# A change to a kernel

A Trainium2 kernel in Tile. Each change is traced through the code before it is run; then its result is given, and at the end why.

## The inputs

From the reference program:

~~~python
D_MODEL = 1024
BATCH = 1
SEQ = 256
DEPTH = 1
D_MIX = D_MODEL
D_CONV = D_MIX // 2
CONV_GROUPS = 8
D_GLA = D_MIX - D_CONV
GLA_HEADS = 4
HEAD_V = D_GLA // GLA_HEADS
HEAD_K = HEAD_V // 2
D_GLA_K = GLA_HEADS * HEAD_K
GATE_RANK = 16
GATE_NORMALIZER = 16.0
CHUNK = 64
D_FF = 2816
CONV_WIDTH = 3
EPS = 1e-6
SPLIT_SIZES = (D_CONV, D_CONV, D_CONV,
               D_GLA_K, D_GLA_K, D_GLA, D_GLA,
               GATE_RANK, GATE_RANK)
D_IN = sum(SPLIT_SIZES)
QBLK = 128
P_DIM = 256
MLA_HEADS = 8
Q_LORA = 256
KV_LORA = 128
NOPE_D = 64
ROPE_D = 32
V_D = 64
ROPE_THETA = 10000.0
ML_HEADS = 4
ML_HD = 128
ML_W = ML_HEADS * ML_HD
CONV_K = 4
MIX_W = MLA_HEADS * V_D + ML_W
IN_W = Q_LORA + KV_LORA + ROPE_D + ML_W + ML_W + ML_HEADS + ML_HEADS
N_GROUPS = 4
EXPERTS_PER_GROUP = 8
N_EXPERTS = N_GROUPS * EXPERTS_PER_GROUP
TOP_K = 2
D_EXPERT = 256
MOE_BLK = 128
_drawn_inputs = setup_inputs
def setup_inputs(seed=0):
    out = dict(first_inputs(seed))
    for name, value in second_inputs(seed + 1).items():
        if name != "x":
            out[name + "_2"] = value
    return out
def setup_inputs(seed=0):
    import zlib
    import numpy as np
    out = dict(_drawn_inputs(seed))
    spreads = {}
    factors = {'gate_bias_fwd': 2.871,
     'gate_bias_bwd': 2.804,
     'q_norm_g_2': 8.0,
     'kv_norm_g_2': 7.984,
     'conv_b_2': 3.882,
     'b_igate_2': 64.0,
     'mh_norm_g_2': 13.791,
     'ml_skip_2': 24.863,
     'b_router_group_2': 64.0,
     'b_router_expert_2': 42.057,
     'norm_ple_g_2': 64.0,
     'norm_ffn_g_2': 6.189}
    for name, (base, spread) in spreads.items():
        noise = np.random.default_rng([zlib.crc32(name.encode()), seed]).standard_normal(out[name].shape)
        drawn = base * np.exp(spread * noise) if base else spread * noise
        out[name] = jnp.asarray(drawn.astype(out[name].dtype))
    for name, factor in factors.items():
        out[name] = (out[name] * factor).astype(out[name].dtype)
    return out
~~~

## The kernel

This version passes the check below. Parts that the changes do not touch are left out, as marked.

~~~python
import math
from contextlib import ExitStack
import numpy as np
import concourse.bass as bass
import concourse.tile as tile
from concourse import mybir
FT = mybir.dt.float32
FR = mybir.dt.float32r
BF = mybir.dt.bfloat16
I32 = mybir.dt.int32
U32 = mybir.dt.uint32
AF = mybir.ActivationFunctionType
OP = mybir.AluOpType
AX = mybir.AxisListType
PSUM = bass.MemoryType.PSUM
T = 256
D = 1024
KT = 8
FF = 22
EPS = 1e-6
LAG = 2
COLS = {}
def _col_layout():
    at = 0
# ... lines 25 to 51 left out
    def activation(self, out, in_, func, **kw):
        name = self.SETS.get(func)
        if name:
            self.table(name)
        i = self.eng.activation(out, in_, func, **kw)
        if name:
            if self.load is not None:
                self.order(i.ins, self.load)
            self.users.append(i.ins)
        return i
class Kern:
    def __init__(self, ctx, tc, I, out, dump=None):
        self.ctx, self.tc, self.I, self.out, self.dump = ctx, tc, I, out, dump
        self.nc = tc.nc
        self.V, self.A, self.PE, self.SP, self.G = self.nc.vector, Act(tc), self.nc.tensor, self.nc.sync, self.nc.gpsimd
    def col(self, name, i=0, rows=slice(None)):
        at, n = COLS[name]
        return self.cols[rows, at + i:at + i + 1]
    def copy_r(self, out, in_, scale=1.0):
        self.A.activation(out, in_, AF.Copy, scale=scale)
    def split(self, hl, src, scale=None):
        if scale is None:
            self.A.activation(hl[:, 0], src, AF.Copy)
            self.V.tensor_tensor(hl[:, 1], src, hl[:, 0].bitcast(FT), op=OP.subtract)
        else:
            self.A.activation(hl[:, 0], src, AF.Copy, scale=scale)
            self.V.scalar_tensor_tensor(hl[:, 1], src, scale, hl[:, 0].bitcast(FT), op0=OP.mult, op1=OP.subtract)
    def mm3(self, ps, wH, wL, xH, xL, first, last):
        mm = self.PE.matmul
        mm(ps, wH, xH, start=first, stop=False, skip_group_check=True)
        mm(ps, wH, xL, start=False, stop=False, skip_group_check=True)
        mm(ps, wL, xH, start=False, stop=last, skip_group_check=True)
    def mm(self, ps, lhsT, rhs, first=True, last=True):
        self.PE.matmul(ps, lhsT, rhs, start=first, stop=last, skip_group_check=True)
    def rsqrt(self, out, src):
        self.A.activation(out, src, AF.Ln, bias=self.epsc[:, 0:1])
        self.A.activation(out, out, AF.Exp, scale=-0.5)
    def acc(self, name="acc"):
        return self.pp.tile([128, 512], FT, name=name, tag="acc", bufs=4)
    def bank(self, name="mm"):
        return self.pp.tile([128, 512], FT, name=name, tag="mm", bufs=4)
# ... lines 93 to 102 left out
    def _load(self):
        j = self.n_load
        if j < len(self.pages):
            src, n = self.pages[j]
# ... lines 107 to 110 left out
    def _prep(self):
        u = self.n_prep
        pg, i = self.where[u]
        while pg not in self.raw_t:
            self._load()
        hl = self.wring.tile([128, 2, 1024], FR, name="hl", tag="hl", bufs=self.hl_bufs)
# ... lines 117 to 132 left out
    def strips(self, extra=None, bank=None):
        bank = bank or self.bank
        ps = [bank(), bank()]
# ... lines 136 to 154 left out
    def run(self):
        tc, nc, ctx = self.tc, self.nc, self.ctx
        self.const = ctx.enter_context(tc.tile_pool(name="const", bufs=1))
# ... lines 158 to 164 left out
        self.lp = ctx.enter_context(tc.tile_pool(name="long", bufs=1, reuse_waits="tile"))
        with tc.tile_pool(name="b1", bufs=1) as self.b1:
# ... lines 167 to 171 left out
        if self.dump in ("x1", "x2"):
# ... lines 173 to 177 left out
    def consts(self):
        nc, V, A, G = self.nc, self.V, self.A, self.G
        c = self.const
        jp = self.bm.tile([128, 128], I32, name="jp")
        G.iota(jp, pattern=[[1, 128]], base=0, channel_multiplier=-1)
        self.ident = c.tile([128, 128], FT, name="ident")
        V.tensor_scalar(self.ident, jp, 0, None, op0=OP.is_equal)
        self.ident1 = self.bm.tile([128, 128], FT, name="ident1")
        V.tensor_scalar(self.ident1, self.ident, 1.0, None, op0=OP.add)
        self.upper = c.tile([128, 128], I32, name="upper")
        V.tensor_scalar(self.upper, jp, 0, None, op0=OP.is_gt)
        self.ones = c.tile([128, 128], FT, name="ones")
        G.memset(self.ones, 1.0)
        self.onesh = c.tile([128, 128], FT, name="onesh")
        G.memset(self.onesh, 1.0 / 128)
    def mixer(self, bm_cm):
        nc, V, A, G, PE, SP = self.nc, self.V, self.A, self.G, self.PE, self.SP
        I, b1, c, bm = self.I, self.b1, self.const, self.bm
        mm, mm3, col = self.mm, self.mm3, self.col
# ... lines 197 to 214 left out
        xHL = self.lp.tile([128, 2, KT, T], FR, name="xHL", tag="hlA")
# ... lines 216 to 218 left out
        for kt in range(KT):
# ... lines 220 to 226 left out
        for kt in range(0, KT, 2):
# ... lines 228 to 241 left out
        for kt in range(KT):
# ... lines 243 to 250 left out
        V.scalar_tensor_tensor(q, pq, 0.125, rb_b2, op0=OP.mult, op1=OP.mult)
        V.tensor_tensor(k, pk, rb_b2, op=OP.mult)
        V.tensor_tensor(rb2, rb, rb, op=OP.mult)
# ... lines 254 to 262 left out
        for s in range(4):
            src = ppre[s // 2][:, (s % 2) * T:(s % 2 + 1) * T]
            A.activation(e[:, s], src, AF.Abs, bias=col("gate_bias", s))
            V.tensor_scalar(mn[:, s], src, col("gate_bias", s), 0.0, op0=OP.add, op1=OP.min)
        A.activation(e, e, AF.Exp, scale=-1.0)
        A.activation(e, e, AF.Ln, bias=self.epsc[:, 1:2])
# ... lines 269 to 274 left out
        for d, m in ((0, 63), (1, 64)):
            sl = cum[:, 2 * d:2 * d + 2]
# ... lines 277 to 281 left out
        A.activation(en, cmf, AF.Exp, scale=-1.0 / 16)
        A.activation(ep, cmf, AF.Exp, scale=1.0 / 16)
        A.activation(fac, fac, AF.Exp, scale=1.0 / 16)
# ... lines 285 to 289 left out
        for u in range(4):
            hl = self.take().rearrange("p a (k m) -> p a k m", k=2)
# ... lines 292 to 305 left out
        ps = [[self.acc() for r in range(2)] for d in range(2)]
        at = bm.tile([128, 2, 2, 2, 128], FT, name="at")
# ... lines 308 to 328 left out
        for g, pg in enumerate(self.strips()):
# ... lines 330 to 358 left out
        pc, pv_ = self.strips()
        gcr, u0 = cvt("gcr"), cvt("u")
        V.tensor_tensor(gcr, pc, rb2_b2, op=OP.mult)
        V.tensor_tensor(u0, pv_, gcr, op=OP.mult)
        po = [self.acc(), self.acc()]
# ... lines 364 to 366 left out
        for g in range(2):
# ... lines 368 to 374 left out
            sl = slice(2 * g, 2 * g + 2)
# ... lines 376 to 383 left out
        pb, pc = self.strips()
        conv_out(0, u0, pb)
        gcr, u1 = cvt("gcr"), cvt("u")
        V.tensor_tensor(gcr, pc, rb2_b2, op=OP.mult)
        pv_, pb = self.strips()
        V.tensor_tensor(u1, pv_, gcr, op=OP.mult)
        conv_out(2, u1, pb)
        acc = [self.acc() for _ in range(4)]
        order = (0, 1, 4, 5, 6, 7, 2, 3)
        for n, kt in enumerate(order[:6]):
# ... lines 394 to 397 left out
        xHL = self.lp.tile([128, 2, KT, T], FR, name="xHL2", tag="hlA")
# ... lines 399 to 402 left out
    def boundary(self, acc, xT, g_post, g_next, xHL):
        V, A, b1, mm, col = self.V, self.A, self.b1, self.mm, self.col
        sq = b1.tile([128, KT, T], FT, name="sqy", tag="w8", bufs=3)
        y = b1.tile([128, KT, T], FT, name="yg", tag="w8", bufs=3)
        ps = self.bank()
# ... lines 408 to 418 left out
        for b in range(4):
            sl = slice(2 * b, 2 * b + 2)
# ... lines 421 to 427 left out
        ps = self.bank()
        for kt in range(KT):
            self.mm(ps[:, 0:T], self.onesD, self.sq[:, kt], kt == 0, kt == KT - 1)
        self.rsqrt(out, ps[:, 0:T])
    def feed_forward(self):
        V, A, b1, mm, col, tc = self.V, self.A, self.b1, self.mm, self.col, self.tc
        ff_cm = tc.tile_pool(name="ff", bufs=1, reuse_waits="tile")
        ff = ff_cm.__enter__()
        self.b2c_cm = tc.tile_pool(name="b2c", bufs=1, side="right", reuse_waits="tile")
        self.b2c = self.b2c_cm.__enter__()
        r2 = b1.tile([128, T], FT, name="rn", tag="rp", bufs=2)
        acc = [self.acc() for _ in range(4)]
        NG = FF // 2
        aHL = {}
        for n in range(NG + 1):
            if n < NG:
                pg = self.strips()
# ... lines 445 to 449 left out
                for h in range(2):
                    V.tensor_tensor(w[:, 2 * h:2 * h + 2], pg[h], rb, op=OP.mult)
                    for s in range(2):
                        j = 2 * h + s
                        i = h * FF + 2 * n + s
                        A.activation(u[:, j], w[:, j], AF.Copy, scale=col("conv_ffn", 44 + i))
                        V.scalar_tensor_tensor(u[:, j, 1:], w[:, j, :-1], col("conv_ffn", i), u[:, j, 1:], op0=OP.mult,
                                               op1=OP.add)
                        V.scalar_tensor_tensor(u[:, j, :-1], w[:, j, 1:], col("conv_ffn", 88 + i), u[:, j, :-1],
# ... lines 459 to 462 left out
                aHL[n] = ff.tile([128, 2, 2, T], FR, name="aHL", tag="aHL", bufs=3)
                self.split(aHL[n], u[:, 2:4])
            if n:
                a = aHL.pop(n - 1)
                if n == NG:
                    self.rows_product(acc, [self.take(), self.take()], [a[:, :, 0], a[:, :, 1]], False, True)
                    self.pump()
                else:
                    for j in range(2):
                        self.rows_product(acc, [self.take()], [a[:, :, j]], n == 1 and j == 0, False)
                        self.pump()
            if n == 2:
                self.consts2(ff)
            if n == 4:
# ... lines 477 to 483 stand in the diff
        ff_cm.__exit__(None, None, None)
        if self.dump == "x2":
            self.SP.dma_start(self.out, self.x2T)
    def bcast_rows(self, ap, n, rows=128):
        return bass.AP(tensor=ap.tensor, offset=ap.offset, ap=[[0, rows], [1, n]])
    def consts2(self, ff):
        V, A, G, SP, c, b2c, I, col = self.V, self.A, self.G, self.SP, self.const, self.b2c, self.I, self.col
        self.w_m = b2c.tile([128, 3, 4, 128], FT, name="w_m")
        SP.dma_start(self.w_m, I["w_m"])
        self.wr = c.tile([128, KT, 36], FT, name="wr")
# ... lines 494 to 501 stand in the diff
        pi_ = ff.tile([128, T], I32, name="pos_i", tag="cv", bufs=3)
        G.dma_start(pi_[r], self.bcast_rows(I["pos"], T, 64))
        cs = self.cs = b2c.tile([128, T], FT, name="cs")
        G.memset(cs[0:64], 1.0)
        ang = ff.tile([128, T], FT, name="ang", tag="cv", bufs=3)
        kk = ff.tile([128, T], FT, name="kk", tag="cv", bufs=3)
        V.tensor_copy(ang[r], pi_[r])
        V.tensor_scalar(ang[r], ang[r], col("rope", 0, r), None, op0=OP.mult)
        V.tensor_scalar(kk[r], ang[r], 1.0 / (2 * math.pi), col("rope", 1, r), op0=OP.mult, op1=OP.add)
        V.tensor_scalar(kk[r], kk[r], 12582912.0, None, op0=OP.add)
# ... lines 512 to 514 left out
        V.tensor_scalar(ang[r], ang[r], col("rope", 2, r), 3.1415925, op0=OP.add, op1=OP.min)
        V.tensor_scalar(ang[r], ang[r], -3.1415925, None, op0=OP.max)
        A.activation(cs[r], ang[r], AF.Sin)
        V.tensor_scalar(cs[r], cs[r], col("rope", 3, r), None, op0=OP.mult)
        tri = self.tri = b2c.tile([128, 384], FT, name="tri")
        G.memset(tri, 0.0)
        for a0 in (0, 256):
            G.affine_select(out=tri[:, a0:a0 + 128], in_=tri[:, a0:a0 + 128], pattern=[[1, 128]], base=0,
                            channel_multiplier=-1, compare_op=OP.is_ge, fill=1e30)
        sel = self.sel = b2c.tile([128, 4, 128], FT, name="sel")
        G.memset(sel, 1.0)
        G.affine_select(out=sel, in_=sel, pattern=[[-1, 4], [0, 128]], base=-32, channel_multiplier=1,
                        compare_op=OP.is_equal, fill=0.0)
        rep = self.rep = b2c.tile([128, 64], FT, name="rep")
        for i in range(2):
            for j in range(2):
                V.tensor_copy(rep[64 + 32 * i:96 + 32 * i, 32 * j:32 * j + 32], self.ident[0:32, 0:32])
        mrow = self.mrow = b2c.tile([128, 128], BF, name="mrow")
        mcol = self.mcol = b2c.tile([128, 2, 512], BF, name="mcol")
        G.memset(mrow, 0.0)
        G.memset(mrow[0:1, 0:64], 1.0)
        G.memset(mcol, 0.0)
        G.memset(mcol[0:1, 0].rearrange("p (a k) -> p a k", a=4)[:, :, 64:128], -1e30)
        G.memset(mcol[0:1, 1].rearrange("p (a k) -> p a k", a=2)[:, :, 192:256], -1e30)
        self.rows = b2c.tile([128, 3, T], FT, name="rows")
        G.memset(self.rows, 0.0)
    def block2(self):
        tc, nc, c = self.tc, self.nc, self.const
        V, A, G, PE, SP, I = self.V, self.A, self.G, self.PE, self.SP, self.I
        mm, mm3, col = self.mm, self.mm3, self.col
        lp = self.lp
        b2_cm = tc.tile_pool(name="b2", bufs=1, reuse_waits="tile")
        b2 = b2_cm.__enter__()
        x2T, r3, cs = self.x2T, self.r3, self.cs
# ... lines 549 to 567 left out
        V.tensor_tensor(fz[g], pmi[g, 0], r3[g], op=OP.mult)
# ... lines 569 to 571 left out
        A.activation(fe[g], fz[g], AF.Abs, bias=col("gate_if", 1, g))
        A.activation(fe[g], fe[g], AF.Exp, scale=-1.0)
        A.activation(fe[g], fe[g], AF.Ln, bias=self.epsc[g, 1:2])
# ... lines 575 to 580 left out
        A.activation(rr, rr, AF.Exp, scale=-0.5)
# ... lines 582 to 588 left out
        V.tensor_tensor_scan(out=bb[g], data0=fz[g], data1=fe[g], initial=0.0, op0=OP.add, op1=OP.subtract)
        V.scalar_tensor_tensor(rows[g, 0], iz[g], col("gate_if", 0, g), bb[g], op0=OP.add, op1=OP.subtract)
        V.tensor_tensor_scan(out=rows[g, 1], data0=rows[g, 0], data1=rows[g, 0], initial=0.0, op0=OP.max, op1=OP.max)
        V.tensor_tensor(iz[g], bb[g], rows[g, 1], op=OP.add)
        A.activation(rows[g, 2], iz[g], AF.Exp, scale=-1.0)
# ... lines 594 to 600 left out
        for b, ps in enumerate(self.strips(bank=self.acc)):
# ... lines 602 to 608 left out
        for b, ps in enumerate(self.strips(bank=self.acc)):
            V.tensor_tensor(sz[:, 2 * b:2 * b + 2], ps, r3b, op=OP.mult)
        A.activation(sz, sz, AF.Silu)
        hl = self.take()
# ... lines 613 to 625 left out
        for u in range(2):
            hl = self.take().rearrange("p a (h k m) -> p a h k m", h=4, k=2)
# ... lines 628 to 639 left out
        def soft(t, h0):
            n = 4 if t == 0 else 2
            ks = 128 * (t + 1)
# ... lines 643 to 657 left out
        def attend(hp, p0, p1):
            po = self.acc()
# ... lines 660 to 716 left out
        def ml_out(hp):
# ... lines 718 to 755 left out
            for i in range(2):
                h = 2 * hp + i
                V.scalar_tensor_tensor(o[:, i], ps[:, i * T:(i + 1) * T], col("mh_norm", h), xc[:, h], op0=OP.mult,
                                       op1=OP.add)
            V.tensor_tensor(o, o, sz[:, 2 * hp:2 * hp + 2], op=OP.mult)
            self.split(yHL[:, :, 4 + 2 * hp:6 + 2 * hp], o)
# ... lines 762 to 777 left out
        self.ring = self.ctx.enter_context(tc.tile_pool(name="ring", bufs=1, reuse_waits="tile"))
        self.load_pages(2 + self.NR)
        acc = [[self.acc() for n in range(2)] for t in range(2)]
        for t in range(2):
            for kt in range(KT):
                mm(acc[t][kt // 4][:, (kt % 4) * 128:(kt % 4 + 1) * 128], x2T[:, kt, t * 128:(t + 1) * 128], self.ident,
                   kt % 4 == 0, False)
        for kts in [(kt,) for kt in range(5)] + [(5, 6, 7)]:
            hls = [self.take() for _ in kts]
            for t in range(2):
                ts = slice(t * 128, (t + 1) * 128)
                for n in range(2):
                    ns = slice(n * 512, (n + 1) * 512)
                    for hl, kt in zip(hls, kts):
                        mm3(acc[t][n], yHL[:, 0, kt, ts], yHL[:, 1, kt, ts], hl[:, 0, ns], hl[:, 1, ns], False,
                            kt == KT - 1)
            self.pump()
        self.x3_ps = acc
        self.b2c_cm.__exit__(None, None, None)
        self.wring_cm.__exit__(None, None, None)
        if self.dump == "x3":
            x3 = c.tile([128, 2, D], FT, name="x3", tag="c8")
            for t in range(2):
                for n in range(2):
                    V.tensor_copy(x3[:, t, n * 512:(n + 1) * 512], acc[t][n])
# ... lines 803 to 815 stand in the diff
                self.page2 = self.lp.tile([128, 2, 2048], dt, name="pg2", tag="hlB")
            t = self.page2[:, j]
            if dt != self.page2.dtype:
# ... lines 819 to 826 stand in the diff
    def load_pages(self, n):
        while self.todo and self.n_page < n:
            e, j = self.todo.pop(0)
            self.epages[e, j] = self.page(self.I["we"][3 * e + j])
    def rsqrt_col(self, pool, out, x, n):
        V = self.V
        yi = pool.tile([128, n], I32, name="rs_i", tag="rs_i", bufs=2)
        t = pool.tile([128, n], FT, name="rs_t", tag="rs_t", bufs=2)
        V.tensor_scalar(yi, x.bitcast(I32), 1, None, op0=OP.logical_shift_right)
        V.tensor_scalar(yi, yi, -1, 0x5f3759df, op0=OP.mult, op1=OP.add)
        y = yi.bitcast(FT)
        for i in range(3):
            V.tensor_tensor(t, y, y, op=OP.mult)
            V.scalar_tensor_tensor(t, t, -0.5, x, op0=OP.mult, op1=OP.mult)
            V.scalar_tensor_tensor(out, t, 1.5, y, op0=OP.add, op1=OP.mult)
            y = out
    def moe(self):
        tc, nc, c, lp = self.tc, self.nc, self.const, self.lp
        V, A, G, PE, SP, I = self.V, self.A, self.G, self.PE, self.SP, self.I
        mm, mm3, col = self.mm, self.mm3, self.col
        ctx = self.ctx
# ... lines 848 to 854 stand in the diff
        G.iota(ie, pattern=[[256, 32]], base=0, channel_multiplier=0, allow_small_or_imprecise_dtypes=True)
        ig = mp.tile([128, 16], FT, name="ig")
        G.iota(ig, pattern=[[512, 16]], base=0, channel_multiplier=0, allow_small_or_imprecise_dtypes=True)
        rev = mp.tile([128, 8], FT, name="rev")
        G.iota(rev, pattern=[[-1, 8]], base=8, channel_multiplier=0, allow_small_or_imprecise_dtypes=True)
        upb = mp.tile([128, 128], BF, name="upb")
        V.tensor_copy(upb, self.upper)
        onb = mp.tile([128, 128], BF, name="onb")
        V.memset(onb, 1.0)
        x3 = c.tile([128, 2, D], FT, name="x3", tag="c8")
        hr = lp.tile([128, 2, 2, D], FR, name="hr", tag="hlA")
        ss = mp.tile([128, 4], FT, name="ss")
        xt = mp.tile([128, 2, KT, 128], FT, name="x3T", tag="xg", bufs=2)
        lg = mp.tile([128, 2, 36], FT, name="lg")
        r4 = mp.tile([128, 2], FT, name="r4")
        for t in range(2):
            for n in range(2):
                ps = self.x3_ps[t][n]
                ns = slice(n * 512, (n + 1) * 512)
                V.tensor_copy(x3[:, t, ns], ps)
                sqj = mp.tile([128, 512], FT, name="sqj", tag="gh", bufs=2)
                A.activation(sqj, ps, AF.Square, accum_out=ss[:, 2 * t + n:2 * t + n + 1])
            s1 = ss[:, 2 * t:2 * t + 1]
            V.tensor_tensor(s1, s1, ss[:, 2 * t + 1:2 * t + 2], op=OP.add)
            V.tensor_scalar(s1, s1, 1.0 / D, EPS, op0=OP.mult, op1=OP.add)
            for n in range(2):
                pt = self.bank()
                for k in range(4):
                    kt = 4 * n + k
                    PE.transpose(pt[:, k * 128:(k + 1) * 128], x3[:, t, kt * 128:(kt + 1) * 128], self.ident)
                A.activation(xt[:, t, 4 * n:4 * n + 4], pt.rearrange("p (k m) -> p k m", k=4), AF.Copy)
            A.activation(hr[:, 0, t], x3[:, t], AF.Copy)
            (V, G)[t].tensor_tensor(hr[:, 1, t], x3[:, t], hr[:, 0, t].bitcast(FT), op=OP.subtract)
            self.rsqrt_col(mp, r4[:, t:t + 1], s1, 1)
            pr = self.bank()
            for kt in range(KT):
                mm(pr[:, 0:36], xt[:, t, kt], self.wr[:, kt], kt == 0, kt == KT - 1)
            V.scalar_tensor_tensor(lg[:, t], pr[:, 0:36], r4[:, t:t + 1], self.br, op0=OP.mult, op1=OP.add)
        def first_max(src, n, name):
            m = mp.tile([128, 2], FT, name=name + "m")
            V.tensor_reduce(m, src, axis=AX.X, op=OP.max)
            eq = mp.tile([128, 2, n], FT, name=name + "e")
            V.tensor_tensor(eq, src, m[:, :, None].to_broadcast([128, 2, n]), op=OP.is_equal)
            V.tensor_tensor(eq, eq, rev[:, None, 0:n].to_broadcast([128, 2, n]), op=OP.mult)
            k = mp.tile([128, 2], FT, name=name + "k")
# ... lines 900 to 905 stand in the diff
        V.tensor_tensor(gd, gl, gm[:, :, None].to_broadcast([128, 2, 4]), op=OP.subtract)
        A.activation(gd, gd, AF.Exp)
        es = mp.tile([128, 2, 4, 8], FT, name="es")
        V.tensor_tensor(es, lg[:, :, 0:32].rearrange("p t (g e) -> p t g e", g=4),
                        go[:, :, :, None].to_broadcast([128, 2, 4, 8]), op=OP.mult)
# ... lines 911 to 917 left out
        for n, o in enumerate((o1, o2)):
# ... lines 919 to 921 left out
            oh.append(t_.rearrange("p t g e -> p t (g e)"))
        V.tensor_tensor(pk, oh[0], oh[1], op=OP.add)
        prk = self.bank()
# ... lines 925 to 931 left out
        mxi = mp.tile([128, 1], I32, name="mxi")
        V.tensor_copy(mxi, mxc)
        cw = mp.tile([128, 5, 2], FT, name="cw")
        p2 = mp.tile([128, 2], FT, name="p2")
        gs = mp.tile([128, 2], FT, name="gs")
        V.tensor_tensor(p2, m2, m1, op=OP.subtract)
        A.activation(p2, p2, AF.Exp)
        V.tensor_reduce(gs, gd, axis=AX.X, op=OP.add)
        V.scalar_tensor_tensor(gs, p2, 1.0, gs, op0=OP.add, op1=OP.mult)
        V.reciprocal(cw[:, 2], gs)
        V.tensor_tensor(cw[:, 3], cw[:, 2], p2, op=OP.mult)
        rk = mp.tile([128, 2, 32], FT, name="rk")
        V.tensor_tensor(rk, prk[:, 0:64].rearrange("p (t e) -> p t e", t=2), ie[:, None].to_broadcast([128, 2, 32]),
                        op=OP.add)
        for n in range(2):
            V.tensor_tensor(oh[n], oh[n], rk, op=OP.mult)
            V.tensor_reduce(cw[:, n], oh[n], axis=AX.X, op=OP.add)
# ... lines 949 to 954 stand in the diff
        def gather_prep(b):
            gh = mp.tile([128, 2, T], FR, name="gh", tag="gh", bufs=2)
            for t in range(2):
                for j in range(2):
                    g = 2 * b + j
                    o = gh[:, t, j * 128:(j + 1) * 128]
                    V.tensor_scalar(o, ic, cg[:, 0, t, g:g + 1], None, op0=OP.is_equal)
                    V.scalar_tensor_tensor(o, ic, cg[:, 1, t, g:g + 1], o.bitcast(FT), op0=OP.is_equal, op1=OP.add)
            xgs[b] = (gh, mp.tile([128, KT, T], FT, name="xg", tag="xg", bufs=2))
        def gather(b, k2):
            gh, xg = xgs[b]
            ps = self.bank()
            for k in range(2):
                kt = 2 * k2 + k
                ks = slice(kt * 128, (kt + 1) * 128)
                for t in range(2):
                    for s in range(2):
                        mm(ps[:, k * T:(k + 1) * T], hr[:, s, t, ks], gh[:, t], t + s == 0, t + s == 2)
                if k:
                    A.activation(xg[:, kt], ps[:, k * T:(k + 1) * T], AF.Copy, scale=col("g_moe", kt))
                else:
                    V.tensor_scalar(xg[:, kt], ps[:, k * T:(k + 1) * T], col("g_moe", kt), None, op0=OP.mult)
        def scatter_prep(g):
            gt = mp.tile([128, T], FR, name="gt", tag="gt", bufs=2)
            ws = mp.tile([128, 4], FT, name="wsl", tag="wsl", bufs=3)
# ... lines 980 to 986 stand in the diff
            V.tensor_tensor(ws[:, 2:3], ws[:, 0:1], ws[:, 1:2], op=OP.add)
            V.scalar_tensor_tensor(jk, gt.bitcast(FT), 1.0, rowb[:, 4], op0=OP.mult, op1=OP.mult, accum_out=ws[:, 3:4])
            gts[g] = (gt, ws[:, 2:3], ws[:, 3:4])
        ys = {}
        def up(g):
            xg = xgs[g // 2][1]
            ps = self.bank()
            for kt in range(KT):
                for e in range(2):
# ... lines 996 to 1002 stand in the diff
        def act_t(a):
# ... lines 1004 to 1010 stand in the diff
            gt, ws = gts[g][:2]
            yh = mp.tile([128, 2, D], FR, name="yh", tag="yh", bufs=1)
            for n in range(2):
                ps = self.bank()
                ns = slice(n * 512, (n + 1) * 512)
                for f in range(2):
                    for e in range(2):
                        w = pages[2 * g + e, 2].rearrange("p (f n) -> p f n", f=2)
                        mm(ps[64 * e:64 * e + 64], at[:, f, 64 * e:64 * e + 64], w[:, f, ns], f == 0, f == 1)
                A.activation(yh[:, 0, ns], ps, AF.Copy, scale=ws)
                V.scalar_tensor_tensor(yh[:, 1, ns], ps, ws, yh[:, 0, ns].bitcast(FT), op0=OP.mult, op1=OP.subtract)
            ys[g] = yh
        def scatter(g):
            gt, yh = gts.pop(g)[0], ys.pop(g)
# ... lines 1025 to 1036 stand in the diff
            ps = self.bank()
# ... lines 1038 to 1044 stand in the diff
        scatter_prep(0)
        for g in range(16):
            b = g // 2 + 1
# ... lines 1048 to 1054 stand in the diff
            at = act_t(a)
# ... lines 1056 to 1081 stand in the diff
            t = slice(h * 128, (h + 1) * 128)
            for n in range(2):
                ns = slice(n * 512, (n + 1) * 512)
                ps = self.bank()
# ... lines 1086 to 1108 stand in the diff
                    V.scalar_tensor_tensor(gh[:, t], ids[:, 0:2 * NS], cw[:, 1, t:t + 1], gh[:, t].bitcast(FT),
                                           op0=OP.is_equal, op1=OP.add)
                xg = mp.tile([128, KT, 2 * NS], FT, name="xgo", tag="xg", bufs=2)
                for kt in range(KT):
                    ps = self.bank()
                    ks = slice(kt * 128, (kt + 1) * 128)
                    for t in range(2):
# ... lines 1116 to 1129 stand in the diff
                    V.scalar_tensor_tensor(gt[0:NS], rowb[0:NS, 1], pid, gt[0:NS].bitcast(FT), op0=OP.is_equal, op1=OP.add)
                    for n in range(2):
                        V.scalar_tensor_tensor(jk[0:NS], rowb[0:NS, n], pid, rowb[0:NS, 2 + n], op0=OP.is_equal,
                                               op1=OP.mult, accum_out=ws[0:NS, n:n + 1])
# ... lines 1134 to 1146 stand in the diff
                        ns = slice(n * 512, (n + 1) * 512)
                        ps = self.bank()
                        for f in range(2):
                            w = pg[2].rearrange("p (f n) -> p f n", f=2)
                            mm(ps[0:NS], at[:, f], w[:, f, ns], f == 0, f == 1)
                        A.activation(yh[0:NS, 0, ns], ps[0:NS], AF.Copy, scale=ws[0:NS, 2:3])
                        V.scalar_tensor_tensor(yh[0:NS, 1, ns], ps[0:NS], ws[0:NS, 2:3], yh[0:NS, 0, ns].bitcast(FT),
                                               op0=OP.mult, op1=OP.subtract)
                    for t in range(2):
# ... lines 1156 to 1218 stand in the diff
def _unit(a):
    return np.ascontiguousarray(a).reshape(128, 1024)
def _pages(units):
    assert len(units) % 2 == 0
    u = np.stack(units).reshape(len(units) // 2, 2, 128, 1024).transpose(0, 2, 1, 3)
    return np.ascontiguousarray(u).reshape(len(units) // 2, 128, 2048)
def layout(x):
    f = np.float32
    g = {k: np.asarray(v) for k, v in x.items()}
    A = {}
    A["xT"] = np.ascontiguousarray(g["x"][0].T.reshape(8, 128, T).transpose(1, 0, 2))
    cols = np.zeros((128, NCOL), f)
    def put(name, a):
        at, n = COLS[name]
        a = np.asarray(a, f)
        cols[:a.shape[1], at:at + n] = a.reshape(n, -1).T
# ... lines 1235 to 1250 left out
    put("g_ple", g["norm_ple_g_2"].reshape(8, 128))
    at = COLS["gate_if"][0]
    cols[32:36, at] = g["b_igate_2"][0]
    cols[32:36, at + 1] = g["b_fgate_2"][0]
    at = COLS["rope"][0]
    inv = (f(1) / np.power(f(10000.0), np.arange(0, 32, 2, dtype=f) / f(32))).astype(f)
    cols[64:128, at] = np.tile(inv, 4)
    cols[64:96, at + 1] = 0.25
    cols[64:96, at + 2] = math.pi / 2
    cols[64:96, at + 3] = 1.0
    cols[96:112, at + 3] = -1.0
    cols[112:128, at + 3] = 1.0
    at = COLS["slot"][0]
# ... lines 1264 to 1285 left out
    for kt in (0, 1, 4, 5, 6, 7, 2, 3):
# ... lines 1287 to 1321 left out
    wr = np.concatenate([g["w_router_expert_2"][0], g["w_router_group_2"][0]], 1)
# ... lines 1323 to 1346 left out
~~~

## The check

Each version is built for the chip and then run in the instruction-level simulator with its race detector on. The run must end, and the outputs must be finite and agree with the reference within bounds. A version can fail by a data race, a semaphore race, a deadlock, NaN or inf, wrong values, a read of memory that it has not written, or a refusal by the build. The simulator fills memory that was never written with NaN and refuses most reads of bytes that still belong to an earlier tile. Tile gives a tile its slot at its first write; tiles of one tag take their slots in the order in which the code first writes them, while other ready work may be reordered; a deadlock over slots is found when the kernel is built. The race detector takes semaphore waits and drains, with what follows from them, as order. Queue order serves between TensorE's matmuls and transposes, except in the row-tile case below; on another engine it does not order a compute instruction's write after an earlier compute instruction's read, whatever the distance. It also counts as data races, when nothing orders them, two engines on one PSUM bank and 32-partition quadrant, reads included; two matmuls from different row tiles of one tiling mode into one bank and quadrant; and two Pool instructions in which different Q7 cores both read or both write the same 16 partitions, the cores being counted from each operand's start partition. A wait on an engine's compute instruction covers its earlier compute instructions. Most reads of SBUF or PSUM bytes last written under another tensor's name are refused, padding included.

## Change 1, to the kernel above

~~~diff
--- before.py
+++ after.py
@@ -477,7 +477,7 @@
                 self.page_init()
                 self.wple = self.page(self.I["w_ple"][0])
                 self.load_pages(2)
-        self.r3 = self.const.tile([128, T], FT, name="r3")
+        self.r3 = self.b2c.tile([128, T], FT, name="r3")
         self.x2T = self.xT
         xHL = self.lp.tile([128, 2, KT, T], FR, name="x2HL", tag="hlA")
         self.boundary(acc, self.xT, "g_ffn_post", "g_mix2", xHL)
@@ -494,8 +494,6 @@
         SP.dma_start(self.wr, I["w_r"])
         self.br = c.tile([128, 36], FT, name="br")
         SP.dma_start(self.br, self.bcast_rows(I["b_r"], 36))
-        self.pT = c.tile([128, 2, T], FT, name="pT")
-        SP.dma_start(self.pT, I["pT"])
         at = COLS["g_moe"][0]
         V.tensor_tensor(self.wr, self.wr, self.cols[:, at:at + KT, None].to_broadcast([128, KT, 36]), op=OP.mult)
         r = slice(64, 128)
@@ -803,13 +801,13 @@
             SP.dma_start(self.out, x3)
             return
         self.moe()
-    NR, NX = 11, 2
+    NR, NX = 11, 3
     def page_init(self):
         self.n_page = 0
         self.todo = [(2 * g + e, j) for g in range(16) for j in range(3) for e in range(2)]
         self.epages = {}
     def page(self, src, dt=FT):
-        j = self.n_page % (2 + self.NR + self.NX)
+        j = self.n_page % (3 + self.NR + self.NX)
         self.n_page += 1
         if j < 2:
             if j == 0:
@@ -819,8 +817,10 @@
                 t = t.bitcast(dt)
         elif j < 2 + self.NR:
             t = self.ring.tile([128, 2048], dt, name="pg", tag=f"pg{j}")
+        elif j < 2 + self.NR + self.NX:
+            t = self.mp.tile([128, 2048], dt, name="px", tag=f"px{j}")
         else:
-            t = self.mp.tile([128, 2048], dt, name="px", tag="px", bufs=self.NX)
+            t = self.const.tile([128, 2048], dt, name="pc", tag="c8")
         if src is not None:
             self.SP.dma_start(t, src)
         return t
@@ -848,7 +848,7 @@
         mp = self.mp = ctx.enter_context(tc.tile_pool(name="moe", bufs=1, side="right", reuse_waits="tile"))
         pages, load_pages = self.epages, self.load_pages
         load_pages(2 + self.NR + self.NX)
-        ic = mp.tile([128, 128], FT, name="ic")
+        ic = c.tile([128, 128], FT, name="ic", tag="onesh")
         G.iota(ic.rearrange("p (e r) -> p e r", e=2), pattern=[[256, 2], [1, 64]], base=0, channel_multiplier=0,
                allow_small_or_imprecise_dtypes=True)
         ie = mp.tile([128, 32], FT, name="ie")
@@ -900,6 +900,9 @@
             V.tensor_reduce(k, eq, axis=AX.X, op=OP.max)
             V.tensor_tensor(eq, eq, k[:, :, None].to_broadcast([128, 2, n]), op=OP.is_equal)
             return m, eq
+        pT = mp.tile([128, 2, T], FT, name="pT", tag="gh", bufs=2)
+        A.dma_start(pT, I["pT"])
+        load_pages(3 + self.NR + self.NX)
         gl = lg[:, :, 32:36]
         gm, go = first_max(gl, 4, "g")
         gd = mp.tile([128, 2, 4], FT, name="gd")
@@ -949,6 +952,8 @@
         cg = mp.tile([128, 2, 2, 16], FT, name="cg")
         V.tensor_tensor(cg, cw[:, 0:2, :, None].to_broadcast([128, 2, 2, 16]),
                         ig[:, None, None].to_broadcast([128, 2, 2, 16]), op=OP.subtract)
+        identR = c.tile([128, 128], FR, name="identR", tag="upper")
+        V.tensor_copy(identR, self.ident)
         acc = [[self.acc() for n in range(2)] for t in range(2)]
         xgs = {}
         gts = {}
@@ -980,7 +985,7 @@
             pid = col("slot", g)
             V.tensor_scalar(gt, rowb[:, 0], pid, None, op0=OP.is_equal)
             V.scalar_tensor_tensor(gt, rowb[:, 1], pid, gt.bitcast(FT), op0=OP.is_equal, op1=OP.add)
-            jk = mp.tile([128, T], FT, name="jk", tag="jk", bufs=2)
+            jk = mp.tile([128, T], FT, name="jk", tag="jkk")
             for n in range(2):
                 V.scalar_tensor_tensor(jk, rowb[:, n], pid, rowb[:, 2 + n], op0=OP.is_equal, op1=OP.mult,
                                        accum_out=ws[:, n:n + 1])
@@ -996,7 +1001,7 @@
                     w = pages[2 * g + e, kt // 4].rearrange("p (k n) -> p k n", k=4)
                     s0 = (g % 2) * 128 + 64 * e
                     mm(ps[64 * e:64 * e + 64], xg[:, kt, s0:s0 + 64], w[:, kt % 4], kt == 0, kt == KT - 1)
-            a = mp.tile([128, T], FT, name="ea", tag="ea", bufs=2)
+            a = mp.tile([128, T], FT, name="ea", tag="ea")
             A.activation(a, ps[:, 0:T], AF.Silu, scale=gts[g][2])
             V.scalar_tensor_tensor(a, ps[:, T:2 * T], gts[g][2], a, op0=OP.mult, op1=OP.mult)
             return a
@@ -1004,7 +1009,7 @@
             ps = self.bank()
             for f in range(2):
                 PE.transpose(ps[:, f * 128:(f + 1) * 128], a[:, f * 128:(f + 1) * 128], self.ident)
-            at = mp.tile([128, 2, 128], FT, name="eat", tag="eat", bufs=2)
+            at = mp.tile([128, 2, 128], FT, name="eat", tag="eat")
             V.tensor_copy(at, ps[:, 0:T].rearrange("p (f s) -> p f s", f=2))
             return at
         def down(g, at):
@@ -1025,12 +1030,16 @@
             for t in range(2):
                 for n in range(2):
                     for s in range(2):
-                        mm(acc[t][n], gt[:, t * 128:(t + 1) * 128], yh[:, s, n * 512:(n + 1) * 512],
-                           g == 0 and s == 0, g == 15 and s == 1)
+                        mm(acc[t][n], gt[:, t * 128:(t + 1) * 128], yh[:, s, n * 512:(n + 1) * 512], False,
+                           g == 15 and s == 1)
         gather_prep(0)
         for k2 in range(4):
             gather(0, k2)
-        self.ple()
+        for t in range(2):
+            for n in range(2):
+                for s in range(2):
+                    mm(acc[t][n], identR, hr[:, s, t, n * 512:(n + 1) * 512], s == 0, False)
+        self.ple(pT)
         rowb = mp.tile([128, 5, T], FT, name="rowb", tag="rowb")
         V.tensor_copy(cw[:, 4], r4)
         for n2 in range(3):
@@ -1038,7 +1047,7 @@
             nn = 2 if n2 < 2 else 1
             for n in range(nn):
                 for t in range(2):
-                    dg = mp.tile([128, 128], FT, name="dg", tag="dg", bufs=3)
+                    dg = mp.tile([128, 128], FT, name="dg", tag="dg", bufs=2)
                     V.tensor_scalar(dg, self.ident, cw[:, 2 * n2 + n, t:t + 1], None, op0=OP.mult)
                     mm(ps[:, n * T + t * 128:n * T + (t + 1) * 128], self.ones, dg)
             A.activation(rowb[:, 2 * n2:2 * n2 + nn], ps[:, 0:nn * T].rearrange("p (a t) -> p a t", a=nn), AF.Copy)
@@ -1048,7 +1057,7 @@
             if g % 2 == 0 and b < 8:
                 gather_prep(b)
             a = up(g)
-            if g:
+            if g and g != 12:
                 scatter(g - 1)
             if b < 8:
                 gather(b, 2 * (g % 2))
@@ -1056,26 +1065,21 @@
             if b < 8:
                 gather(b, 2 * (g % 2) + 1)
             down(g, at)
+            if g == 11:
+                scatter(11)
+                self.overflow(acc, hr, cw, rowb, mxi)
             if g < 15:
                 scatter_prep(g + 1)
-            load_pages(1 + 6 * g + 6 + 2 + self.NR + self.NX)
+            load_pages(1 + 6 * g + 6 + 3 + self.NR + self.NX + (3 if g >= 11 else 0))
+        wpg = [self.page(I["wpg"][j]) for j in range(4)]
         scatter(15)
-        wpg = [self.page(I["wpg"][j]) for j in range(4)]
-        for t in range(2):
-            for n in range(2):
-                sl = x3[:, t, n * 512:(n + 1) * 512]
-                V.tensor_tensor(sl, acc[t][n], sl, op=OP.add)
-        self.overflow(x3, hr, cw, rowb, mxi)
-        if self.dump == "x4":
-            SP.dma_start(self.out, x3)
-            return
-        self.tail(x3, wpg)
-    def ple(self):
+        self.tail(acc, wpg)
+    def ple(self, pT):
         mp = self.mp
         w = [mp.tile([128, 2, 1024], FR, name="wpl", tag="xg", bufs=2), mp.tile([128, 2, 1024], FR, name="wpl", tag="yh")]
         pHL = mp.tile([128, 2, 2, T], FR, name="pHL", tag="rowb")
         self.pl = mp.tile([128, 2, D], FT, name="pl")
-        for hl, src in ((pHL, self.pT), (w[0], self.wple[:, 0:1024]), (w[1], self.wple[:, 1024:2048])):
+        for hl, src in ((pHL, pT), (w[0], self.wple[:, 0:1024]), (w[1], self.wple[:, 1024:2048])):
             self.A.activation(hl[:, 0], src, AF.Copy)
             self.G.tensor_tensor(hl[:, 1], src, hl[:, 0].bitcast(FT), op=OP.subtract)
         for h in range(2):
@@ -1086,23 +1090,21 @@
                 for kt in range(2):
                     self.mm3(ps, pHL[:, 0, kt, t], pHL[:, 1, kt, t], w[kt][:, 0, ns], w[kt][:, 1, ns], kt == 0, kt == 1)
                 self.A.activation(self.pl[:, h, ns], ps, AF.Copy, scale=0.5)
-    def overflow(self, x4, hr, cw, rowb, mxi):
+    def overflow(self, acc, hr, cw, rowb, mxi):
         tc, nc, mp = self.tc, self.nc, self.mp
         V, A, G, PE, SP, I = self.V, self.A, self.G, self.PE, self.SP, self.I
         mm, col = self.mm, self.col
         NS = 96
         most = nc.values_load(mxi[0:1, 0:1], min_val=0, max_val=T)
+        pg = [self.page(None) for _ in range(3)]
         with tc.If(most > 64):
-            ids = mp.tile([128, 2 * NS + 2], FT, name="ids")
+            ids = self.const.tile([128, 2 * NS + 2], FT, name="ids", tag="wr")
             G.iota(ids[:, 0:2 * NS], pattern=[[1, 2 * NS]], base=64, channel_multiplier=0,
                    allow_small_or_imprecise_dtypes=True)
             G.iota(ids[:, 2 * NS:], pattern=[[NS, 2]], base=64, channel_multiplier=1, allow_small_or_imprecise_dtypes=True)
             with tc.For_i(0, 32, 1) as e:
-                pg = []
                 for j in range(3):
-                    t = self.ring.tile([128, 2048], FT, name="po", tag=f"pg{2 + j}")
-                    SP.dma_start(t, I["we"][bass.ds(e * 3 + j, 1)].rearrange("o p n -> p (o n)"))
-                    pg.append(t)
+                    SP.dma_start(pg[j], I["we"][bass.ds(e * 3 + j, 1)].rearrange("o p n -> p (o n)"))
                 gh = mp.tile([128, 2, 2 * NS], FR, name="gho", tag="gh", bufs=2)
                 for t in range(2):
                     V.tensor_scalar(gh[:, t], ids[:, 0:2 * NS], cw[:, 0, t:t + 1], None, op0=OP.is_equal)
@@ -1116,14 +1118,13 @@
                         for s in range(2):
                             mm(ps[:, 0:2 * NS], hr[:, s, t, ks], gh[:, t], t + s == 0, t + s == 2)
                     V.tensor_scalar(xg[:, kt], ps[:, 0:2 * NS], col("g_moe", kt), None, op0=OP.mult)
-                acc = [[self.acc() for n in range(2)] for t in range(2)]
                 for q in range(2):
                     ps = self.bank()
                     for kt in range(KT):
                         w = pg[kt // 4].rearrange("p (k n) -> p k n", k=4)
                         mm(ps[0:NS], xg[:, kt, q * NS:(q + 1) * NS], w[:, kt % 4], kt == 0, kt == KT - 1)
                     gt = mp.tile([128, T], FR, name="gto", tag="gt", bufs=2)
-                    jk = mp.tile([128, T], FT, name="jko", tag="jk", bufs=2)
+                    jk = mp.tile([128, T], FT, name="jko", tag="jkk")
                     ws = mp.tile([128, 4], FT, name="wso", tag="wsl", bufs=3)
                     pid = ids[0:NS, 2 * NS + q:2 * NS + q + 1]
                     V.tensor_scalar(gt[0:NS], rowb[0:NS, 0], pid, None, op0=OP.is_equal)
@@ -1134,13 +1135,13 @@
                     V.tensor_tensor(ws[0:NS, 2:3], ws[0:NS, 0:1], ws[0:NS, 1:2], op=OP.add)
                     V.scalar_tensor_tensor(jk[0:NS], gt[0:NS].bitcast(FT), 1.0, rowb[0:NS, 4], op0=OP.mult, op1=OP.mult,
                                            accum_out=ws[0:NS, 3:4])
-                    a = mp.tile([128, T], FT, name="eao", tag="ea", bufs=2)
+                    a = mp.tile([128, T], FT, name="eao", tag="ea")
                     A.activation(a[0:NS], ps[0:NS, 0:T], AF.Silu, scale=ws[0:NS, 3:4])
                     V.scalar_tensor_tensor(a[0:NS], ps[0:NS, T:2 * T], ws[0:NS, 3:4], a[0:NS], op0=OP.mult, op1=OP.mult)
                     pt = self.bank()
                     for f in range(2):
                         PE.transpose(pt[:, f * NS:(f + 1) * NS], a[0:NS, f * 128:(f + 1) * 128], self.ident[0:NS, 0:NS])
-                    at = mp.tile([128, 2, NS], FT, name="eato", tag="eat", bufs=2)
+                    at = mp.tile([128, 2, NS], FT, name="eato", tag="eat")
                     V.tensor_copy(at, pt[:, 0:2 * NS].rearrange("p (f s) -> p f s", f=2))
                     yh = mp.tile([128, 2, D], FR, name="yho", tag="yh", bufs=1)
                     for n in range(2):
@@ -1156,63 +1157,67 @@
                         for n in range(2):
                             for s in range(2):
                                 mm(acc[t][n], gt[0:NS, t * 128:(t + 1) * 128], yh[0:NS, s, n * 512:(n + 1) * 512],
-                                   q == 0 and s == 0, q == 1 and s == 1)
-                for t in range(2):
-                    for n in range(2):
-                        sl = x4[:, t, n * 512:(n + 1) * 512]
-                        V.tensor_tensor(sl, acc[t][n], sl, op=OP.add)
+                                   False, False)
                 V.tensor_scalar(ids, ids, 256.0, None, op0=OP.add)
-    def tail(self, x4, wpg):
-        tc, nc, c, lp, mp = self.tc, self.nc, self.const, self.lp, self.mp
-        V, A, G, PE, SP, I = self.V, self.A, self.G, self.PE, self.SP, self.I
-        mm, mm3, col = self.mm, self.mm3, self.col
+    def tail(self, acc, wpg):
+        lp, mp = self.lp, self.mp
+        V, A, PE, SP, I = self.V, self.A, self.PE, self.SP, self.I
         gf = mp.tile([128, D], FT, name="gf", tag="xg", bufs=2)
         SP.dma_start(gf, self.bcast_rows(I["g_final"], D))
         hls = []
         for kt in range(KT):
             hl = self.page(None, FR).rearrange("p (a n) -> p a n", a=2)
-            self.split(hl, wpg[kt // 2][:, (kt % 2) * 1024:(kt % 2 + 1) * 1024])
+            self.split(hl, wpg[kt // 2][:, (kt % 2) * 1024:(kt % 2 + 1) * 1024], self.col("g_ple", kt))
             hls.append(hl)
-        sqj = mp.tile([128, D], FT, name="sqk", tag="xg", bufs=2)
-        ss = mp.tile([128, 2], FT, name="ss5")
+        x4 = self.page(None).rearrange("p (t n) -> p t n", t=2)
+        if self.dump == "x4":
+            for t in range(2):
+                for n in range(2):
+                    V.tensor_copy(x4[:, t, n * 512:(n + 1) * 512], acc[t][n])
+            SP.dma_start(self.out, x4)
+            return
+        xHL = lp.tile([128, 2, 2, KT * 128], FR, name="x4HL", tag="hlA")
+        sqj = mp.tile([128, 512], FT, name="sqk", tag="gh", bufs=2)
+        ss = mp.tile([128, 4], FT, name="ss5")
         r5 = mp.tile([128, 2], FT, name="r5")
         for t in range(2):
-            A.activation(sqj, x4[:, t], AF.Square, accum_out=ss[:, t:t + 1])
-        V.tensor_scalar(ss, ss, 1.0 / D, EPS, op0=OP.mult, op1=OP.add)
-        self.rsqrt_col(mp, r5, ss, 2)
-        V.tensor_scalar(r5, r5, 0.5, None, op0=OP.mult)
-        xHL = lp.tile([128, 2, KT, T], FR, name="x4HL", tag="hlA")
-        for k2 in range(4):
-            ps = self.bank()
-            for k in range(2):
-                kt = 2 * k2 + k
-                for t in range(2):
-                    PE.transpose(ps[:, k * T + t * 128:k * T + (t + 1) * 128], x4[:, t, kt * 128:(kt + 1) * 128],
-                                 self.ident)
-                self.split(xHL[:, :, kt], ps[:, k * T:(k + 1) * T], col("g_ple", kt))
+            for n in range(2):
+                ns = slice(n * 512, (n + 1) * 512)
+                V.tensor_copy(x4[:, t, ns], acc[t][n])
+                A.activation(sqj, acc[t][n], AF.Square, accum_out=ss[:, 2 * t + n:2 * t + n + 1])
+                ps = self.bank()
+                for k in range(4):
+                    kt = 4 * n + k
+                    PE.transpose(ps[:, k * 128:(k + 1) * 128], x4[:, t, kt * 128:(kt + 1) * 128], self.ident)
+                self.split(xHL[:, :, t, ns], ps)
+            s1 = ss[:, 2 * t:2 * t + 1]
+            V.tensor_tensor(s1, s1, ss[:, 2 * t + 1:2 * t + 2], op=OP.add)
+            V.tensor_scalar(s1, s1, 4.0 / D, 4 * EPS, op0=OP.mult, op1=OP.add)
+            self.rsqrt_col(mp, r5[:, t:t + 1], s1, 1)
         out = mp.tile([128, 2, D], FT, name="fo", tag="yh")
-        th = mp.tile([128, 2, 512], FT, name="th", tag="rowb")
         s6 = mp.tile([128, 4], FT, name="s6")
         r6 = mp.tile([128, 2], FT, name="r6")
         for t in range(2):
-            ts = slice(t * 128, (t + 1) * 128)
-            acc = [self.acc(), self.acc()]
-            for kt in range(KT):
-                for n in range(2):
-                    ns = slice(n * 512, (n + 1) * 512)
-                    mm3(acc[n], xHL[:, 0, kt, ts], xHL[:, 1, kt, ts], hls[kt][:, 0, ns], hls[kt][:, 1, ns], kt == 0,
-                        kt == KT - 1)
             for n in range(2):
                 ns = slice(n * 512, (n + 1) * 512)
-                A.activation(th[:, n], acc[n], AF.Tanh, scale=r5[:, t:t + 1])
-                V.scalar_tensor_tensor(th[:, n], th[:, n], 1.0, self.pl[:, t, ns], op0=OP.add, op1=OP.mult)
-                V.tensor_tensor(x4[:, t, ns], x4[:, t, ns], th[:, n], op=OP.add)
-                A.activation(sqj[:, ns], x4[:, t, ns], AF.Square, accum_out=s6[:, 2 * t + n:2 * t + n + 1])
-            V.tensor_tensor(ss[:, t:t + 1], s6[:, 2 * t:2 * t + 1], s6[:, 2 * t + 1:2 * t + 2], op=OP.add)
-            V.tensor_scalar(ss[:, t:t + 1], ss[:, t:t + 1], 1.0 / D, EPS, op0=OP.mult, op1=OP.add)
-            self.rsqrt_col(mp, r6[:, t:t + 1], ss[:, t:t + 1], 1)
-            V.scalar_tensor_tensor(out[:, t], x4[:, t], r6[:, t:t + 1], gf, op0=OP.mult, op1=OP.mult)
-            SP.dma_start(self.out[:, t], out[:, t])
+                ps = self.bank()
+                for kt in range(KT):
+                    ks = slice(kt * 128, (kt + 1) * 128)
+                    self.mm3(ps, xHL[:, 0, t, ks], xHL[:, 1, t, ks], hls[kt][:, 0, ns], hls[kt][:, 1, ns], kt == 0,
+                             kt == KT - 1)
+                th = mp.tile([128, 512], FT, name="th", tag="gh", bufs=2)
+                A.activation(th, ps, AF.Tanh, scale=r5[:, t:t + 1])
+                V.scalar_tensor_tensor(th, th, 1.0, self.pl[:, t, ns], op0=OP.add, op1=OP.mult)
+                V.tensor_tensor(x4[:, t, ns], x4[:, t, ns], th, op=OP.add)
+                A.activation(th, x4[:, t, ns], AF.Square, accum_out=s6[:, 2 * t + n:2 * t + n + 1])
+            s1 = s6[:, 2 * t:2 * t + 1]
+            V.tensor_tensor(s1, s1, s6[:, 2 * t + 1:2 * t + 2], op=OP.add)
+            V.tensor_scalar(s1, s1, 1.0 / D, EPS, op0=OP.mult, op1=OP.add)
+            self.rsqrt_col(mp, r6[:, t:t + 1], s1, 1)
+            for n in range(2):
+                ns = slice(n * 512, (n + 1) * 512)
+                V.scalar_tensor_tensor(out[:, t, ns], x4[:, t, ns], r6[:, t:t + 1], gf[:, ns], op0=OP.mult, op1=OP.mult)
+                SP.dma_start(self.out[:, t, ns], out[:, t, ns])
 def _strip(w, cols):
     k = w.shape[0] // 128
     return w[:, cols].reshape(k, 128, -1).transpose(1, 0, 2)
~~~

### Trace

1. Hunks in order.
   - `r3` moves from `const` to `b2c`.
   - `pT` leaves `consts2`.
   - `NX` goes from 2 to 3 and the page ring has 17 places. Places 13 to 15 are `px13..15` in `mp`; place 16 is `const` tag `c8`.
   - `ic` takes tag `onesh`. `pT` becomes a `gh` tile loaded by `A.dma_start`, followed by `load_pages(17)`. `identR` takes tag `upper`.
   - `jk` is retagged `jkk`, single; `ea` and `eat` become single; `dg` goes to 2.
   - Scatter no longer starts `acc`; four pairs of identity matmuls do.
   - `overflow` moves to g = 11, takes three pages and adds into `acc`; `ids` takes tag `wr`. The load limit gains 3 from g = 11.
   - `wpg` loads before `scatter(15)`.
   - `tail` reads `acc`, scales the weights by `g_ple`, takes `x4` from the ring, and uses `bank()` for its products.

2. `r3`: `b2c` is entered at the top of `feed_forward`, before the `r3` tile. The printed readers are in `block2`, and `self.b2c_cm.__exit__` comes after the last page product there. Lifetime holds.

3. Is `A.dma_start` a legal name? `A` is the `Act` wrapper, whose printed method is `activation`; lines 25 to 51 are left out. Whether it forwards other names is not printed, so this remains a small risk. As a transfer it is plain fp32 into SBUF, and an ACT-issued DMA is allowed.

4. `pT` in tag `gh`, two slots, 2 KiB each. First writes go in the order sqj, sqj, sqj, sqj, `pT`, gh(0). The squares are free once ACT finishes them. `pT` takes one slot and gh(0) the other. gh(1) comes at g = 0, after `self.ple(pT)`, whose last `pT` reader is the Pool subtract. There is no cycle.

5. Can page 16 in `c8` overwrite `x3` too soon? The `x3` readers are the transposes, the `hr` copy and the subtract, all written before `load_pages(3 + self.NR + self.NX)`. The old late reader, `V.tensor_tensor(sl, acc[t][n], sl, ...)`, is removed. SP waits for those readers, and none of them needs a page. Closed.

6. Residual. `identR` is an FR copy of `ident`, in the slot of `upper`, whose printed last reader is `V.tensor_copy(upb, self.upper)`. `mm(acc[t][n], identR, hr[:, s, t, ...], s == 0, False)` gives hi + lo = x3, 128 by 512, a full bank. With `start` at s = 0 the bits over that bank are cleared, and PE queue order puts scatter's start=False products afterwards. The earlier `x3_ps` banks were read before, so the four `acc` slots are free. Both operands are FR.

7. `ic` and `ids`. `ic` is 512 B in `onesh`; any `onesh` readers lie in omitted earlier lines. `ids` is 194 columns in the `wr` slot of 288, and the two iotas write 192 + 2, every column that is read. `wr` was last read by the router products.

8. Page arithmetic before overflow. Page 0 is `wple`, experts start at 1. At g = 0 the limit is 1+6+17 = 24: pages 17 to 23 replace 0 to 6, all consumed (page 0 in `ple`). At g = 10 the limit is 84, so `n_page` is 84. Overflow takes 84, 85, 86: places 16, 0, 1, replacing pages 67, 68, 69. Expert group 11 owns 67 to 72, read by `up(11)`/`down(11)` already. The new `page2` needs 68 and 69 both free; they are.

9. The limit at g = 11 is 1+66+6+17+3 = 93, so pages 87 to 92 are requested, replacing 70 to 75. Pages 73, 74, 75 belong to group 12 and are not consumed. Is that a lost page or a cycle? A slot is handed over at the first write, after the old tile's release, which depends on all its accessors. So the SP transfers for 90 to 92 wait for `up(12)`. `up(12)` needs pages 73 to 76, loaded long before, and `gts[12]`, prepared on other engines. No later SP transfer is needed by it. It is a stall, not a cycle.

10. Continuing: expert number 82 sits at page 83, number 83 at page 87, number 95 at page 99. At g = 12 pages 93 to 98 replace 76 to 81, where 79 to 81 wait on `up(13)`. Group 13 reads 79 to 83 and 87, all requested before. At g = 13 page 99 replaces 82. Groups 14 and 15 read 88 to 93 and 94 to 99. Indices in `epages` are by (e, j), so the shift does no harm.

11. Live tiles at overflow. `scatter(11)` has popped `gt` and `yh`; `scatter_prep(12)` follows. `xg`: xgs[6] is filled during g = 10 and 11 and is read at 12 and 13; xgs[5] is finished. `xgo` takes the free slot. Would xgs[7] then be forced onto xgs[6]'s slot? Slots come from a free pool, so xgs[7] takes the one `xgo` left; up(13) is not needed first. `gh`, `jkk`, `ea`, `eat` are free too. At g = 12 `g != 12` skips the second scatter of 11; at 13 `scatter(12)` runs.

12. Does the loop order its refilled pages? All three transfers and their readers lie in the `For_i` body, whose back edge drains and barriers. The `acc` matmuls there have start and stop False and 96 contraction rows from partition 0. The earlier scatter and the later one write the same banks from PE row 0, so no second row tile appears. Their final stop is g = 15, s = 1. If the branch is skipped, the three pages are never read.

13. Single `ea`: `up(g+1)` is written after `act_t(g)`. Single `eat`: `act_t(g+1)` after `down(g)`. Neither asks for a second live tile.

14. Tail pages: 100 to 103 are places 15, 16, 0, 1 (old 83, 84, 85, 86); 104 to 111 are 2 to 9; 112 (`x4`) is 10, old 95 of group 15. All readers precede, apart from scatter, which reads no page.

15. Tail arithmetic. Weights times `g_ple` on contraction row kt·128+p equals the old scaling of x4 transposed. `4.0/D, 4*EPS` under an inverse root gives half, as the old 0.5 did. `xHL` is 16 KiB, as before; transposes put block kt at columns kt·128, and `ks` reads the same. `split(xHL[:, :, t, ns], ps)` has one PSUM input on VectorE, after ACT's copy. `acc[t][n]` is read by VectorE and ScalarE; the Trainium skill's PSUM page makes even two reads on one bank a collision, but Tile serialises a same-bank pair within a tensor.

16. `th` and `sqk` are 2 KiB in `gh`, whose earlier users are gone. `th` is rewritten by ACT after VectorE's add, which also feeds that ACT input. Output halves are stored after their write.

17. Space in the MoE phase: +8192 for a third `px`. Against it: `ic` 512, `jk` 1024, `ea` 1024, `eat` 1024, `dg` 512, `ids` about 776, `pT` 2048, `r3` 1024, together 7944. Growth is about 250 bytes; the full total cannot be formed from the printed lines.

18. Weighing: no certain fault was met. Remaining risks are the unseen `Act` attribute and the 250 bytes, both build refusals, then the early load limit as a slot cycle. The riskiest new access is the load of pages 90 to 92 over pages still to be read, closed by the release waiting on `up(12)`, whose products `mm(ps[64 * e:64 * e + 64], xg[:, kt, s0:s0 + 64], w[:, kt % 4], ...)` need no later load. The forecast is a pass.

Verdict before the run: it passes the check (chance of passing: 72 in 100).

### Result

The version passed the check.

## Why change 1 passed

A near version deadlocked:

~~~text
DeadlockException: Deadlock detected!
Tile gto_6137 (needed by I-6055, BassTileConditionalBlock from kernel.py::1099) is waiting for a slot of tag 'gt' of pool 'moe' (bufs=2); all of that tag's slots are held by gt_5939, gt_6030.
Tile pg_6225 (needed by I-6226, InstDMACopy from kernel.py::825) is waiting for a slot of tag 'pg5' of pool 'ring' (bufs=1); all of that tag's slots are held by pg_5849.
Tile pg_6227 (needed by I-6228, InstDMACopy from kernel.py::825) is waiting for a slot of tag 'pg6' of pool 'ring' (bufs=1); all of that tag's slots are held by pg_5851.
[cut]
~~~

From that version to this one:

~~~diff
--- before.py
+++ after.py
@@ -849,5 +849,4 @@
         pages, load_pages = self.epages, self.load_pages
         load_pages(2 + self.NR + self.NX)
-        pT = mp.tile([128, 2, T], FT, name="pT", tag="gh", bufs=2)
         ic = c.tile([128, 128], FT, name="ic", tag="onesh")
         G.iota(ic.rearrange("p (e r) -> p e r", e=2), pattern=[[256, 2], [1, 64]], base=0, channel_multiplier=0,
@@ -902,4 +901,5 @@
             V.tensor_tensor(eq, eq, k[:, :, None].to_broadcast([128, 2, n]), op=OP.is_equal)
             return m, eq
+        pT = mp.tile([128, 2, T], FT, name="pT", tag="gh", bufs=2)
         A.dma_start(pT, I["pT"])
         load_pages(3 + self.NR + self.NX)
@@ -1058,5 +1058,5 @@
                 gather_prep(b)
             a = up(g)
-            if g:
+            if g and g != 12:
                 scatter(g - 1)
             if b < 8:
@@ -1066,8 +1066,9 @@
                 gather(b, 2 * (g % 2) + 1)
             down(g, at)
+            if g == 11:
+                scatter(11)
+                self.overflow(acc, hr, cw, rowb, mxi)
             if g < 15:
                 scatter_prep(g + 1)
-            if g == 11:
-                self.overflow(acc, hr, cw, rowb, mxi)
             load_pages(1 + 6 * g + 6 + 3 + self.NR + self.NX + (3 if g >= 11 else 0))
         wpg = [self.page(I["wpg"][j]) for j in range(4)]
~~~

The easiest place to break was the slot count at g = 11. `overflow` needs `gt` slots for its two `gto` tiles (q = 0 and 1), and the tag has `bufs=2`. Here `if g == 11: scatter(11)` stands before `self.overflow(acc, hr, cw, rowb, mxi)`, and `scatter_prep(g + 1)` stands after it. So `gt` of group 11 has had its last reader and `gt` of group 12 is not yet written. `if g and g != 12` keeps group 11 from being scattered twice.

The near version ran `scatter_prep(12)` first and left `scatter(11)` to g = 12. Both slots were then held, likely by groups 11 and 12: the message's gt_5939 and gt_6030. The conditional block waited for a slot. Group 11's could be freed only by `scatter(11)`, written after the block and adding into the same `acc` banks, so likely behind it. The single `yh` slot, also held by group 11, was short too.

The deciding rule is from the message and the code: the block gets no slot whose release needs work behind the block. The pg5 and pg6 lines likely follow from it: pages 90 and 91 wait for pages 73 and 74, whose reader `up(12)` also follows the block. The deadlock arose in the build, so no program reached a chip.

The trace in hindsight. The forecast was right. Step 11 decided it, with "`scatter(11)` has popped `gt` and `yh`; `scatter_prep(12)` follows", though it did not say that the opposite order closes a cycle through `acc`; step 18 ranked the page loads as riskier.

Recounted: pages 84 to 86 fall in places 16, 0, 1; limit 93 asks for 87 to 92 over 70 to 75; the last expert is page 99; `x4` is page 112 in place 10; the savings sum to 7944 against 8192.

Step 3 rested on the left-out `Act` lines, step 7 on omitted `onesh` readers, and step 17 could form no total. The pass settles these for the build and simulator, and the stall of step 9 as no cycle.

To carry over. When a conditional block that takes slots of a shared tag is moved into a software-pipelined loop, count that tag's live tiles at the block. Unless enough slots stay free for the block's own tiles, check that each holder's last reader is written before the block, above all when that reader accumulates into banks that the block also writes.
